# A change to a kernel

A Trainium2 kernel in raw Bass. Each change is traced through the code before it is run; then its result is given, and at the end why.

## The inputs

From the reference program:

~~~python
D_MODEL = 1024
BATCH = 1
SEQ = 512
DEPTH = 1
DEC_BATCH = 8
DEC_SEQ = 1
PAST_LEN = 1024
PAGE_SIZE = 128
H_RET = 8
HD_RET = D_MODEL // 16
RET_CHUNK = 128
RET_THETA = 10000.0
H_NSA = 8
G_NSA = 2
R_NSA = H_NSA // G_NSA
HD_NSA = D_MODEL // 16
CMP_BLK = 64
N_SEL = 16
WINDOW = 512
WIN_QBLK = 128
SEL_QCH = 32
SEL_FORCE = 1.0e4
ROPE_THETA = 500000.0
ROPE_DIMS = HD_NSA // 4
N_MEM = 256
H_MEM = 4
HD_MEM = D_MODEL // 8
PEER_KEYS = 128
PEER_HEADS = 8
PEER_DKEY = 128
PEER_TOPK = 16
PEER_CHUNK = 256
N_EXPERTS = PEER_KEYS * PEER_KEYS
EPS = 1e-6
D_RET = H_RET * HD_RET
D_NSA = H_NSA * HD_NSA
D_MIX = D_RET + D_NSA
D_KV = G_NSA * HD_NSA
D_IN = 4 * D_RET + D_NSA + 6 * D_KV + 3 * H_NSA
kernel_name = 'hymba_retnet_nsa_peer_step'
~~~

The reference program's inputs, by name, type and shape:

~~~text
x_prompt: float32 [1, 512, 1024]
x_sample: float32 [8, 1, 1024]
mem_prompt: float32 [1, 256, 1024]
state_ret: float32 [1, 8, 8, 64, 64]
cache_cmp_k: float32 [1, 80, 2, 128, 64]
cache_cmp_v: float32 [1, 80, 2, 128, 64]
cache_slc_k: float32 [1, 80, 2, 128, 64]
cache_slc_v: float32 [1, 80, 2, 128, 64]
cache_win_k: float32 [1, 8, 2, 512, 64]
cache_win_v: float32 [1, 8, 2, 512, 64]
cache_mem_k: float32 [1, 8, 256, 4, 128]
cache_mem_v: float32 [1, 8, 256, 4, 128]
page_table: int32 [8, 8]
norm_mix_g: float32 [1, 1024]
w_in: float32 [1, 1024, 3352]
ret_gn_g: float32 [1, 512]
cmp_w: float32 [1, 2, 64, 64, 64]
cmp_b: float32 [1, 2, 64]
w_out: float32 [1, 1024, 1024]
norm_mem_g: float32 [1, 1024]
mem_norm_g: float32 [1, 1024]
w_mq: float32 [1, 1024, 512]
w_mk: float32 [1, 1024, 512]
w_mv: float32 [1, 1024, 512]
w_mo: float32 [1, 512, 1024]
norm_ffn_g: float32 [1, 1024]
peer_wq: float32 [1, 1024, 1024]
peer_subkeys: float32 [1, 8, 2, 128, 64]
peer_u: float32 [1, 16384, 1024]
peer_v: float32 [1, 16384, 1024]
norm_final_g: float32 [1024]
~~~

## The kernel

This version passes the check below. Parts that the changes do not touch are left out, as marked.

~~~python
from contextlib import ExitStack
import concourse.bass as bass
from concourse import mybir
ALU = mybir.AluOpType
ACT = mybir.ActivationFunctionType
AX = mybir.AxisListType
F32 = mybir.dt.float32
U32 = mybir.dt.uint32
P = 128
D = 1024
KC = D // P
SEQ = 512
PT = SEQ // P
DB = 8
NT = PT + 1
SAMPLE = PT
H = 8
HD = 64
G = 2
# ... lines 20 to 23 left out
BG = DB * G
# ... lines 25 to 28 left out
TOPK = 16
SLOTS = H * TOPK
D_IN = 4 * 512 + 512 + 6 * P + 3 * H
C_RQ, C_RK, C_RV, C_RG, C_NQ, C_CK, C_CV, C_SK, C_SV, C_WK, C_WV, C_NG = (
    0, 512, 1024, 1536, 2048, 2560, 2688, 2816, 2944, 3072, 3200, 3328)
CHUNKS = [(c, min(512, D_IN - c)) for c in range(0, D_IN, 512)]
EPS = 1e-6
NEG = -1.0e30
RING = 8
TURNS = SLOTS // RING
ROWS = 2 * SLOTS
PE_SLOTS = (1, 4, 7)
V_TURN = [(2 * t + 1) * TURNS for t in range(PT)]
CMP_UNITS = [(0, 0), (0, 1), (1, 0), (1, 1), (0, 2), (1, 2)]
# ... lines 43 to 52 stand in the diff
def rows_of(t):
    return P if t < PT else DB
class Arena:
    def __init__(self, tensor, at, end):
        self.tensor, self.at, self.end = tensor, at, end
    def take(self, *shape):
        n = 1
        for s in shape:
            n *= s
        a = self.at
        self.at += n
        assert self.at <= self.end, (self.at, self.end)
# ... lines 65 to 71 left out
def trunk_kernel(nc, a, c, out):
    with ExitStack() as ctx:
# ... lines 74 to 79 left out
        banks = [ctx.enter_context(nc.psum_tensor(f"bank{i}", [P, 512], F32)) for i in range(8)]
        sc_heads = scratch("sc_heads", (5, DB, 512))
        sc_gates = scratch("sc_gates", (DB, 3 * H))
        sc_cv = scratch("sc_cv", (BG, HD))
# ... lines 84 to 125 left out
        row_idx = sb("row_idx", [P, BG], U32)
# ... lines 127 to 186 left out
        onehot = ar.take(2, TOPK, 16)
        top_v = ar.take(2, TOPK)
        top_f = ar.take(2, TOPK)
        head_v = ar.take(TOPK)
        best_v = ar.take(2, SLOTS)
        best_e = ar.take(SLOTS)
        ab_f = ar.take(2, TOPK)
        pick = ar.take(2, TOPK)
        expert_f = ar.take(SLOTS)
        AREA1, AREA1W = ar.at - x0, XW - (ar.at - x0)
        top_i = sb("top_i", [P, 2, TOPK], U32)
        head_i = sb("head_i", [P, TOPK], U32)
        ab_i = sb("ab_i", [P, 2, TOPK], U32)
        expert = sb("expert", [P, PT, SLOTS], U32)
        expert_s = sb("expert_s", [P, DB], U32)
        cursor = sb("cursor", [P, 2, RING], U32)
        ring = base.part(RING_AT, RING * D).take(RING, D)
        hn_s = base.part(W_BANK, DB * D).take(DB, D)
        ar = base.part(W_BANK, BG * 512)
        key_rows = ar.take(BG, 512)
        val_rows = key_rows
        ar = base.part(W_BANK, BG * 512)
        win_keys = ar.take(BG, 256)
        win_vals = ar.take(BG, 256)
        ar = base.part(W_BANK, BG * 512)
# ... lines 212 to 214 left out
        q_mask = ar.take(BG, 64)
        own_q = ar.take(BG, 64)
# ... lines 217 to 244 left out
        front, back = Group(), Group()
        front.tiles, back.tiles = (0, 1, 2), (3, SAMPLE)
        front.width, back.width = 3 * P, P + DB
        front.at, back.at = {0: 0, 1: P, 2: 2 * P}, {3: 0, SAMPLE: P}
        front.w_out = front.wq = base.part(RING_AT, KC * D).take(KC, D)
        back.w_out = back.wq = base.part(W_BANK, KC * D).take(KC, D)
        front.w_mq, back.w_mq = w_mq1, w_mq2
        front.hnT = base.part(AREA1, AREA1W).take(KC, front.width)
        catT2 = s_all[:, 1, :].rearrange("p (b k r) -> p b k r", b=2, k=KC)
        front.catT = {t: catT2[:, t % 2] for t in front.tiles}
        ar = base.part(NT * D_IN, 3 * D)
        front.qT_m = ar.take(HM, front.width)
        front.oT_m = ar.take(HM, front.width)
        front.qT_p = base.part(NT * D_IN, 3 * D).take(H, front.width)
        probs_at = s_all[:, 0, :].rearrange("p (x b n) -> p x b n", x=4, b=2)
        front.m_probs, front.m_probsT = probs_at[:, 0], probs_at[:, 1]
        ar = base.part(AREA1, AREA1W)
        back.hnT = ar.take(KC, back.width)
        back.catT = {t: back.hnT[:, :, back.at[t]:back.at[t] + rows_of(t)] for t in back.tiles}
        back.qT_p = Arena(arena, ar.at, ar.end).take(H, back.width)
        back.qT_m = ar.take(HM, back.width)
        back.oT_m = ar.take(HM, back.width)
        back.m_probs = ar.take(2, NMEM)
        back.m_probsT = ar.take(2, NMEM)
# ... lines 269 to 331 left out
        key_in = [sem("page_keys_in"), sem("window_keys_in")]
        val_in = [sem("page_values_in"), sem("window_values_in")]
# ... lines 334 to 347 left out
        w_out_in = sem("w_out_in")
        catT_done = sem("catT_done")
        catT_ready = sem("catT_ready")
        out_done = sem("out_done")
        out_added = sem("out_added")
# ... lines 353 to 373 left out
        mo_done = sem("mo_done")
        mo_added = sem("mo_added")
# ... lines 376 to 386 left out
        routed = sem("routed")
# ... lines 388 to 391 left out
        row_in = [sem(f"row_in{k}") for k in range(RING)]
        row_free = [sem(f"row_free{k}") for k in range(RING)]
# ... lines 394 to 429 left out
        def progress(turn):
            for (step, begin), (_, end) in zip(STEP_TURNS, STEP_TURNS[1:]):
                if begin <= turn < end:
                    return step + (turn - begin + 1) / (end - begin + 1)
            return 0 if turn < STEP_TURNS[0][1] else STEP_TURNS[-1][0]
        def advance(steps, last):
            while upcoming.setdefault(steps, 0) <= last:
# ... lines 437 to 440 left out
        def _(sp):
            for t in range(NT):
                src = a["x_prompt"][0, t * P:(t + 1) * P, :] if t < PT else a["x_sample"][:, 0, :]
                sp.dma_start(h[0:rows_of(t), t, :], src).then_inc(x_in, 16)
            for i, name in enumerate(("norm_mix_g", "norm_mem_g", "norm_ffn_g")):
                sp.dma_start(gain[:, i, :], a[name].partition_broadcast(P)).then_inc(consts_in, 16)
            for dst, src in const_loads:
                sp.dma_start(dst[:], src).then_inc(consts_in, 16)
# ... lines 449 to 483 left out
            for name, src in (("s_win_k", "cache_win_k"), ("s_win_v", "cache_win_v")):
                sp.dma_start(out[name][0, :, :, 0:511, :], a[src][0, :, :, 1:512, :]).then_inc(y_stored, 16)
            sp.wait_ge(rows_stored, ROWS_STORED)
            for i, name in enumerate(("p_cmp_k", "p_cmp_v")):
                n = 4 + i
                sp.wait_ge(blkT_done, 8 * (n - 1))
                sp.dma_start(blk_buf[0:BG, n % 2, :], out[name][0, 0].rearrange(
                    "n g (k j) d -> (n g k) (j d)", k=2)).then_inc(own_blk_in[i], 16)
            sp.wait_ge(cmp_ready, 6)
            sp.dma_start(sc_cv, cv_out[0:BG, :]).then_inc(scratch_stored, 16)
            sp.wait_ge(scratch_stored, 16)
            sp.wait_ge(vblk_zero, 1)
            cvr = sc_cv.rearrange("(n g k) d -> g n k d", g=G, k=2)
            for hh in range(H):
                sp.dma_start(c_vblk[hh * 8:hh * 8 + 8, hh * HD:(hh + 1) * HD], cvr[hh // R4]).then_inc(vblk_in, 16)
            sp.wait_ge(state_ready, PT)
# ... lines 500 to 510 stand in the diff
                         a["peer_subkeys"][0].rearrange("h x k d -> k h x d")).then_inc(sub_in, 16)
            sp.dma_start(gain[:, MIX, :], a["norm_final_g"].partition_broadcast(P)).then_inc(fin_gain_in, 16)
            w_mq, w_mo_rows = (a[name].rearrange("(k p) n -> p k n", p=P) for name in ("w_mq", "w_mo"))
            wq = a["peer_wq"].rearrange("(k p) n -> p k n", p=P)
            sp.wait_ge(out_done, 2 * len(front.tiles))
            sp.dma_start(front.w_mq, w_mq).then_inc(mq_in, 16)
            sp.dma_start(front.wq[:, 4:8, :], wq[:, 4:8, :]).then_inc(wq_in, 16)
            sp.wait_ge(mkv_done, 4)
            sp.dma_start(w_mo, w_mo_rows).then_inc(mo_in, 16)
# ... lines 520 to 529 left out
            for i, name in ((S_SK, "s_slc_k"), (S_SV, "s_slc_v")):
                src = out[name][0].rearrange("b g x d -> (b g) x d")
                sp.dma_start(s_rows[0:64, i, :], src.broadcast_to((BG, R4, HD))).then_inc(s_rows_in, 16)
            for i, name in ((S_WK, "s_win_k"), (S_WV, "s_win_v")):
                src = out[name][0].rearrange("b g k d -> (b g) k d")[:, 511:512, :]
                sp.dma_start(s_rows[0:64, i, :], src.broadcast_to((BG, R4, HD))).then_inc(s_rows_in, 16)
            sp.dma_start(col[0:64, 0:3], sc_gates.rearrange("b (h x) -> (b h) x", x=3)).then_inc(s_rows_in, 16)
            sp.wait_ge(ps_done, 4 * len(front.tiles))
            sp.dma_start(own_q[0:64, :, :], c["own_q"]).then_inc(own_in, 16)
            sp.wait_ge(s_oT_done, 1)
            for dst, name, s in ((win_keys, "cache_win_k", key_in[1]), (win_vals, "cache_win_v", val_in[1])):
                sp.dma_start(dst, a[name][0].rearrange("b g (p j) d -> p (b g) (j d)", p=P)).then_inc(s, 16)
# ... lines 542 to 552 left out
            sp.dma_start(back.w_out, w_out).then_inc(w_out_in, 16)
            sp.dma_start(own_m, c["own_m"]).then_inc(own_in, 16)
            sp.wait_ge(out_done, 2 * NT)
# ... lines 556 to 563 left out
            sp.wait_ge(mo_done, 2 * NT)
# ... lines 565 to 570 left out
            for t in range(NT):
                R = rows_of(t)
                sp.wait_ge(y_ready, t + 1)
                dst = out["y_prompt"][0, t * P:(t + 1) * P, :] if t < PT else out["y_sample"][:, 0, :]
                sp.dma_start(dst, hn3[0:R, t, :]).then_inc(y_stored, 16)
# ... lines 576 to 581 left out
        def _(pool):
            pool.wait_ge(idx_ready, 2)
            for i, name in enumerate(("cache_cmp_k", "cache_cmp_v")):
                src = a[name][0].rearrange("n g (k j) d -> (n g k) (j d)", k=2)
                for x in range(2):
                    n = 2 * i + x
                    if n >= 2:
                        pool.wait_ge(blkT_done, 8 * (n - 1))
                    else:
                        pool.wait_ge(proj_done, NT * (len(CHUNKS) - 2 + n))
                    pool.indirect_dma_start(
# ... lines 593 to 611 stand in the diff
                    pool.wait_ge(routed, heads_known)
                    if k:
                        pool.wait_ge(row_free[k], turn)
# ... lines 615 to 632 stand in the diff
                        continue
                    turn0 = (ROWS * t + SLOTS * table) // RING
                    pool.wait_ge(routed, H * (t + 1))
                    with pool.Fori(0, TURNS // 2) as i:
                        for x in range(2):
                            gather_turn(name, t, i * TOPK + x * RING, i * 2 + (turn0 + x), x, H * (t + 1))
            pool.wait_ge(routed, H * NT + 1)
            for x, name in enumerate(("peer_u", "peer_v")):
                for b in range(DB):
                    pool.wait_ge(row_free[b], ROWS * PT // RING + x)
                    gather(name, expert_s[:, b:b + 1], b)
        @block.tensor
        def _(pe):
# ... lines 646 to 651 left out
            def transpose_rows(src, R):
# ... lines 653 to 655 left out
                for half in range(2):
                    bank = claim(half)
                    for q in range(4):
                        k = 4 * half + q
                        ins = pe.transpose(bank[:, q * P:q * P + R], src[0:R, k * P:(k + 1) * P], ident[0:R, 0:R])
# ... lines 661 to 682 left out
            def cmp_products(unit, m):
                kind, x = CMP_UNITS[unit]
                R = P if x < 2 else BG
# ... lines 686 to 697 left out
            for unit, (kind, x) in enumerate(CMP_UNITS):
                R = P if x < 2 else BG
# ... lines 700 to 812 left out
            def output_projection(grp, nth):
                for t in grp.tiles:
# ... lines 815 to 824 left out
                    pe.wait_ge(w_out_in, 16 * nth)
                    pe.wait_ge(catT_ready, 2 * t + 2)
                    for half in range(2):
# ... lines 828 to 830 left out
                        for k in range(KC):
                            ins = pe.matmul(bank[0:R, :], grp.catT[t][:, k, 0:R],
                                            grp.w_out[:, k, half * 512:(half + 1) * 512],
                                            start=(k == 0), stop=(k == KC - 1))
                        ins.then_inc(out_done, 1)
                        freed[b] = (out_added, n + 1)
            def memory_queries(grp, nth):
                for t in grp.tiles:
# ... lines 839 to 875 left out
                ins.then_inc(m_pT_done, 1)
                freed[b] = (m_pT_ready, v + 1)
                if not first:
                    memory_values(grp, v - 1)
                if last:
                    memory_values(grp, v)
            def memory_output(grp, nth):
                pe.wait_ge(mo_in, 16 * nth)
                for t in grp.tiles:
# ... lines 885 to 891 stand in the diff
                                            w_mo[:, hh, half * 512:(half + 1) * 512],
                                            start=(hh == 0), stop=(hh == HM - 1))
                        ins.then_inc(mo_done, 1)
                        freed[b] = (mo_added, n + 1)
            def normed_rowsT(grp):
                for t in grp.tiles:
                    transpose_rows(hn3[:, t, :], rows_of(t))
            def expert_query(grp, nth, hh):
                n = H * (nth - 1) + hh
# ... lines 901 to 953 left out
            units = HM * len(front.tiles)
# ... lines 955 to 963 left out
            for t in front.tiles:
                key_scores_of(front, t)
            def background():
# ... lines 967 to 992 left out
                for kind, nj in enumerate((8, 4)):
                    nc_ = nj // 4
                    keys, vals = ((key_rows, val_rows), (win_keys, win_vals))[kind]
                    pe.wait_ge(key_in[kind], (16 * BG, 16)[kind])
                    for cc in range(nc_):
                        claim(4 + cc)
                    def key_scores(i, gi):
                        bg, cc = divmod(i, nc_)
                        pe.wait_ge(s_keyT_ready, gi + 1)
                        ins = pe.matmul(banks[4 + cc][0:64, :], q_mask[0:HD, bg, :], keyT[0:HD, gi % 2, :],
                                        start=(bg == 0), stop=(bg == BG - 1))
                        return ins
                    for i in range(BG * nc_):
                        bg, cc = divmod(i, nc_)
                        if i and i % 4 == 0:
                            yield 5 + 3 * kind + i / (BG * nc_)
                        bank = claim(gi % 2)
                        for q in range(4):
                            j = 4 * cc + q
                            ins = pe.transpose(bank[0:HD, q * P:(q + 1) * P], keys[:, bg, j * HD:(j + 1) * HD], ident)
# ... lines 1013 to 1017 left out
                    key_scores(BG * nc_ - 1, gi - 1).then_inc(s_sc_done, 1)
# ... lines 1019 to 1029 left out
                    pe.wait_ge(val_in[kind], (16 * BG, 16)[kind])
                    pe.wait_ge(s_pT_ready, 2 + kind)
                    bank = claim(5)
                    for bg in range(BG):
                        for j in range(nj):
                            ins = pe.matmul(bank[0:HD, bg * R4:(bg + 1) * R4], vals[:, bg, j * HD:(j + 1) * HD],
                                            s_probsT[:, j, bg * R4:(bg + 1) * R4], start=(j == 0), stop=(j == nj - 1))
# ... lines 1037 to 1047 left out
                v0 = HM * back.tiles[0]
# ... lines 1049 to 1091 left out
                for b in range(DB):
                    if b == 4:
                        yield 27.5
                    if b % 4 == 0:
                        pe.wait_ge(memkv_in, 16 * (3 + b // 4))
                    for hh in range(HM):
                        cc = hh * DB + b
                        for m in range(2):
                            c0 = m * 512 + hh * P
                            ins = pe.matmul(bank[:, cc:cc + 1], mem_piece[:, b % 4, c0:c0 + P], ms_probsT[:, m, cc:cc + 1],
                                            start=(m == 0), stop=(m == 1))
# ... lines 1103 to 1109 stand in the diff
                normed_rowsT(back)
                for hh in range(H):
                    yield 30 + (hh + 1) / 10
                    expert_query(back, 2, hh)
                yield 31
                pe.wait_ge(qp_ready, 2 * H)
                key_scores_of(back, 3)
                yield STEPS_DONE
            def v_rows(t, turn):
                first = V_TURN[t]
                for j, k in enumerate(PE_SLOTS):
                    pe.wait_ge(row_in[k], 16 * (turn + 1))
                    pe.wait_ge(diag_ready, (TURNS * t + turn - first) * len(PE_SLOTS) + j + 1)
                    for half in range(2):
                        ins = pe.matmul(banks[6 + half][:, :], diag[:, j, :], ring[:, k, half * 512:(half + 1) * 512],
                                        start=(turn == first and j == 0),
                                        stop=(turn == first + TURNS - 1 and j == len(PE_SLOTS) - 1))
# ... lines 1127 to 1133 left out
            for t in range(PT):
# ... lines 1135 to 1138 left out
                for turn in range(V_TURN[t], V_TURN[t] + TURNS):
                    v_rows(t, turn)
                    advance(steps, progress(turn))
# ... lines 1142 to 1147 left out
            for b in range(DB):
                pe.wait_ge(row_in[b], 16 * (ROWS * PT // RING + 2))
# ... lines 1150 to 1154 left out
        def _(act):
            norms = [0]
            order = Order(act, scalar_order)
            def mean_square(x, junk, s=None, v=None):
# ... lines 1159 to 1161 left out
                if s is not None:
# ... lines 1163 to 1169 left out
            def copy_rowsT(dst, c0, R):
                n = copied[0]
                copied[0] += 1
                for half in range(2):
                    act.wait_ge(hnT_done, 2 * n + half + 1)
                    act.activation(dst[:, 4 * half:4 * half + 4, c0:c0 + R],
# ... lines 1176 to 1190 left out
            for unit, (kind, x) in enumerate(CMP_UNITS):
                R = P if x < 2 else BG
# ... lines 1193 to 1196 left out
            for t in range(PT):
                for m in range(7):
                    act.wait_ge(headT_done, 7 * t + m + 1)
                    src = banks[m % 2][0:HD, :].rearrange("p (k r) -> p k r", k=4)
                    if m < 6:
                        dst = (rqT, rkT, nqT)[m // 2][0:HD, 4 * (m % 2):4 * (m % 2) + 4, :]
                    else:
                        dst = kT[0:HD, :, :, t * P:(t + 1) * P].rearrange("p x g r -> p (x g) r")
                    act.activation(dst, src, ACT.Copy, scale=0.125 if m in (4, 5) else 1.0).then_inc(headT_ready, 1)
# ... lines 1206 to 1213 left out
                for u in range(2 * H * t, 2 * H * (t + 1)):
                    kind, hh = divmod(u % 16, H)
                    N = P * (t + 1)
                    if u % 16 == 7:
                        act.wait_ge(gn_var, t + 1)
                        act.activation(gn_r[:, 0:H], gn_v[:, 0:H], ACT.Sqrt, bias=eps_col).then_inc(gn_std, 1)
                    act.wait_ge(max_ready, u + 1)
                    if u >= 3:
                        act.wait_ge(pT_done, u - 2)
# ... lines 1223 to 1230 stand in the diff
                        act.activation(grp.catT[t][:, 4 * half:4 * half + 4, 0:R],
                                       banks[half][:, :].rearrange("p (k r) -> p k r", k=4)[:, :, 0:R],
                                       ACT.Copy).then_inc(catT_ready, 1)
            def tile_norms(grp, s):
                for t in grp.tiles:
                    mean_square(h[0:rows_of(t), t, :], hn3[:, t, :], s, 2 * (t + 1))
            def memory_queries(grp, nth):
                for t in grp.tiles:
                    copy_rowsT(grp.hnT, grp.at[t], rows_of(t))
# ... lines 1240 to 1263 left out
            def normed_rowsT(grp):
                for t in grp.tiles:
# ... lines 1266 to 1270 left out
            def key_scores_of(t):
                R = rows_of(t)
                if t > 2:
                    act.wait_ge(routed, H * (t - 1))
                dst = s_held if t == 2 else s_all[:, t % 2, :]
                for m in range(4):
                    act.wait_ge(ps_done, 4 * t + m + 1)
                    act.activation(dst[0:R, m * 512:(m + 1) * 512], banks[2 + m][0:R, :], ACT.Copy
                                   ).then_inc(ps_ready, 1)
            def expert_weights(t):
                R, n = (P, SLOTS) if t < PT else (DB, DB)
                act.wait_ge(best_shift, t + 1)
                act.activation(best_e[0:R, :], best_e[0:R, :], ACT.Exp).then_inc(best_exp, 1)
                act.wait_ge(gelu_in, t + 1)
# ... lines 1285 to 1294 stand in the diff
            for n in range(4):
                act.wait_ge(mkv_done, n + 1)
                act.activation((mk, mv)[n // 2][:, n % 2, :], banks[(6, 7, 2, 3)[n]][:, :], ACT.Copy).then_inc(mkv_ready, 1)
            for t in range(2):
                act.wait_ge(mkT_done, t + 1)
                act.activation(mkT[:, :, t * P:(t + 1) * P], banks[t][:, :].rearrange("p (k r) -> p k r", k=4),
                               ACT.Copy).then_inc(mkT_ready, 1)
            act.wait_ge(sk_zero, 1)
            for half in range(2):
                act.wait_ge(subT_done, half + 1)
                src = banks[4 + half][:, :].rearrange("p (k r) -> p k r", k=4)
                act.activation(skT[0:64, 4 * half:4 * half + 4, 0:P], src[0:64], ACT.Copy)
                act.activation(skT[64:P, 4 * half:4 * half + 4, P:2 * P], src[64:P], ACT.Copy).then_inc(subT_ready, 1)
            memory_queries(front, 1)
            units = HM * len(front.tiles)
# ... lines 1310 to 1312 left out
            tile_norms(front, mo_added)
# ... lines 1314 to 1316 left out
            for t in front.tiles:
                key_scores_of(t)
            def background():
# ... lines 1320 to 1334 left out
                for kind, nj in enumerate((8, 4)):
                    for i in range(BG * nj // 4):
                        if i and i % 4 == 0:
                            yield 5 + 3 * kind + i / (BG * nj // 4)
# ... lines 1339 to 1345 left out
                                   accum_out=exp_sum[0:64, 0, 1 + kind:2 + kind]).then_inc(s_exp, 1)
                    act.wait_ge(s_pT_done, 2 + kind)
                    act.activation(s_probsT[:, 0:nj, :], banks[2][:, 0:nj * 64].rearrange("p (x r) -> p x r", x=nj),
                                   ACT.Copy).then_inc(s_pT_ready, 1)
                    yield 7 + 3 * kind
                    act.wait_ge(s_oT_done, 1 + kind)
                    act.activation(s_o[0:HD, 0, :], banks[5][0:HD, 0:64], ACT.Copy).then_inc(s_oT_ready, 1)
                    yield 8 + 3 * kind
                yield 14
# ... lines 1355 to 1361 stand in the diff
                act.wait_ge(y_stored, 16 * 6)
                memory_queries(back, 2)
                yield 19
                v0 = HM * back.tiles[0]
                memory_exp(back, v0)
                for v in range(v0, v0 + HM):
                    yield 20 + v - v0
                    memory_unit(back, v, v == v0, v == v0 + HM - 1)
                v = PT * HM
                yield 24
                for g in range(2 * DB):
                    if g:
                        yield 24 + g / (2 * DB)
                    act.wait_ge(m_keyT_done, g + 1)
                    act.activation(mkT_s[:, g % 2, :], banks[g % 2][:, :], ACT.Copy).then_inc(m_keyT_ready, 1)
                yield 25
                act.wait_ge(m_max, v + 1)
                act.activation(ms_probs[0:32, :], banks[2][0:32, 0:NMEM], ACT.Exp, bias=neg_max[0:32, 0:1],
                               accum_out=exp_sum[0:32, 0, 0:1]).then_inc(m_exp, 1)
                yield 27
# ... lines 1382 to 1388 stand in the diff
                yield 28
                tile_norms(back, mo_added)
                yield 30
                normed_rowsT(back)
                for hh in range(H):
                    yield 30 + (hh + 1) / 10
                    expert_query(back, 2, hh)
                yield 31
                key_scores_of(3)
                yield STEPS_DONE
            def v_weights(t, turn):
                for j, k in enumerate(PE_SLOTS):
                    slot = (turn - V_TURN[t]) * RING + k
                    act.wait_ge(row_free[k], turn)
                    act.activation(diag[:, j, :], ident, ACT.Copy, scale=coef[:, slot:slot + 1]).then_inc(diag_ready, 1)
            steps = background()
            for t in range(PT):
                advance(steps, progress(V_TURN[t] - 1))
                expert_weights(t)
                if t == 0:
                    act.wait_ge(routed, H)
# ... lines 1410 to 1413 left out
                for turn in range(V_TURN[t], V_TURN[t] + TURNS):
                    v_weights(t, turn)
                    advance(steps, progress(turn))
# ... lines 1417 to 1422 left out
        def _(dve):
# ... lines 1424 to 1426 left out
            def normed(dst, x, g, s=None, v=None):
# ... lines 1428 to 1433 left out
                if s is not None:
                    dve.wait_ge(s, v)
                return stt(out=dst[0:R, :], in0=x, scalar=r, in1=g[0:R, :], op0=ALU.mult, op1=ALU.mult)
# ... lines 1437 to 1443 left out
            for g in range(G):
                ins = ts(row_idx[:, g:BG:G], page_f[:, 2:10], 32.0, row_add[:, 1 + g:2 + g], ALU.mult, ALU.add)
# ... lines 1446 to 1475 left out
            for unit, (kind, x) in enumerate(CMP_UNITS):
                dve.wait_ge(cmp_done, unit + 1)
                bank = banks[4 + unit % 2]
                if kind == 0:
                    R = P if x < 2 else BG
# ... lines 1481 to 1483 left out
                else:
                    ins = tt(cv_out[0:BG, :], bank[0:BG, 0:HD], cmp_bv[0:BG, :], ALU.add)
# ... lines 1486 to 1510 left out
            for t in range(PT):
# ... lines 1512 to 1567 left out
                    return tt(nsa, nsa, x3, ALU.add)
                pieces = retention_rows()
                for u in range(u0, u0 + 2 * H):
                    if u + 2 < u0 + 2 * H:
                        branch_max(t, u + 2)
                    N = P * (t + 1)
                    dve.wait_ge(pT_done, u + 1)
                    dve.tensor_copy(probsT[:, u % 2, 0:N], banks[3 + u % 2][:, 0:N]).then_inc(pT_ready, 1)
                    if u == u0 + H:
                        order(gated(0))
# ... lines 1578 to 1591 stand in the diff
            def mem_max(v, R=P, b=None):
                dve.wait_ge(m_sc_done, v + 1)
                red(neg_max[0:R, v % 2:v % 2 + 1], banks[v % 2 if b is None else b][0:R, 0:NMEM], AX.X, ALU.max,
                    negate=True).then_inc(m_max, 1)
            def mem_norm(v, dst):
                R = dst.shape[0]
                total = col[0:R, 14 + v % 2:15 + v % 2]
# ... lines 1599 to 1610 stand in the diff
            for v in range(HM * len(front.tiles)):
# ... lines 1612 to 1618 stand in the diff
                row = lambda i: s_rows[0:64, i, :]
                dve.wait_ge(sT_ready, 1)
                dve.wait_ge(own_in, 16)
                tt(q_mask[0:64], own_q[0:64], sqT[0:64, :].unsqueeze(1).broadcast_to((64, BG, 64)), ALU.mult
                   ).then_inc(qmask_ready, 1)
                yield 2
                dve.wait_ge(s_sc_done, 1)
                order(tt(s_scores[0:64, 0:256], banks[1][0:64, 0:256], own_neg[0:64, :], ALU.add))
                red(neg_max[0:64, 0:1], s_scores[0:64, 0:256], AX.X, ALU.max, negate=True).then_inc(s_max, 1)
# ... lines 1628 to 1691 left out
                order(tt(s_prod[0:64], k_d, v_e, ALU.mult))
                yield 14
                stt(out=s_state[0:64].rearrange("p d e -> p (d e)"), in0=s_state[0:64].rearrange("p d e -> p (d e)"),
                    scalar=gamma1[0:64, :], in1=s_prod[0:64].rearrange("p d e -> p (d e)"),
                    op0=ALU.mult, op1=ALU.add).then_inc(s_branch, 1)
                y3 = row(S_Y).unsqueeze(1)
                for _ in group_norm(y3, row(S_U).unsqueeze(1), col[0:64, 9:10], 64, 1, PT):
                    pass
                order(tt(row(S_Y), row(S_Y), gn_rows[0:64, :], ALU.mult))
                order(stt(out=row(S_U), in0=row(S_T), scalar=1.0, in1=row(S_RG), op0=ALU.add, op1=ALU.mult))
# ... lines 1702 to 1708 stand in the diff
                v0 = HM * back.tiles[0]
                mem_max(v0)
                for v in range(v0, v0 + HM):
                    yield 20 + v - v0
                    if v + 1 < v0 + HM:
                        mem_max(v + 1)
                    mem_norm(v, back.m_probs[:, v % 2, :])
                    if v == v0:
                        dve.wait_ge(qm_ready, 2 * HM)
                        dve.wait_ge(own_in, 32)
                        tt(qm_mask.rearrange("p c (h b) -> p c h b", h=HM), own_m.rearrange("p c (h b) -> p c h b", h=HM),
                           back.qT_m[:, :, P:P + DB].unsqueeze(1).broadcast_to((P, 32, HM, DB)), ALU.mult
                           ).then_inc(qmask_ready, 1)
                yield 25
                mem_max(PT * HM, 32, 2)
# ... lines 1724 to 1730 stand in the diff
            def route_head(t, head):
                R = rows_of(t)
                made = [0]
                def step(ins):
                    ins.then_inc(route_step, 1)
                    made[0] += 1
                def step_before(top=False):
                    count = head * ROUTE_STEPS + (ROUTE_STEPS * H * t + made[0])
                    dve.wait_ge(route_step, count)
                    if top and not isinstance(head, int):
                        dve.tensor_copy(waited, eps_col)
                def best16(vals, idx, src):
                    n = src.shape[1]
                    step_before(True)
                    for x in range(n):
                        ins = dve.max(vals[0:R, x, 0:8], src[0:R, x, :])
# ... lines 1747 to 1749 left out
                    for x in range(n):
                        dve.max_index(idx[0:R, x, 0:8], vals[0:R, x, 0:8], src[0:R, x, :])
                        ins = dve.match_replace(src[0:R, x, :], vals[0:R, x, 0:8], src[0:R, x, :], -3.0e38)
# ... lines 1753 to 1755 left out
                    for x in range(n):
                        ins = dve.max(vals[0:R, x, 8:16], src[0:R, x, :])
# ... lines 1758 to 1760 left out
                    for x in range(n):
                        ins = dve.max_index(idx[0:R, x, 8:16], vals[0:R, x, 8:16], src[0:R, x, :])
                    step(ins)
                    yield
                step(dve.tensor_copy(s_head[0:R].rearrange("p x n -> p (x n)"),
                                     s_all[0:R, t % 2, bass.ds(head * 256, 256)]))
# ... lines 1767 to 1770 left out
                step(tt(cand[0:R, :].rearrange("p (i j) -> p i j", i=TOPK),
                        top_v[0:R, 0, :].unsqueeze(2).broadcast_to((R, TOPK, TOPK)),
                        top_v[0:R, 1, :].unsqueeze(1).broadcast_to((R, TOPK, TOPK)), ALU.add))
# ... lines 1774 to 1783 left out
                for x in range(2):
                    ins = tt(onehot[0:R, x], ab_f[0:R, x, :].unsqueeze(2).broadcast_to((R, TOPK, TOPK)),
                             iota16[0:R].unsqueeze(1).broadcast_to((R, TOPK, TOPK)), ALU.is_equal)
# ... lines 1787 to 1789 left out
                for x in range(2):
                    ins = tt(onehot[0:R, x], onehot[0:R, x], top_f[0:R, x, :].unsqueeze(1).broadcast_to((R, TOPK, TOPK)),
# ... lines 1792 to 1800 left out
                assert made[0] == ROUTE_STEPS
                yield
                step_before()
                dve.tensor_copy(best_v[0:R, t % 2, bass.ds(head * TOPK, TOPK)], head_v[0:R, :])
                experts = expert[:, t, :] if t < PT else expert_f
                dve.tensor_copy(experts[0:R, bass.ds(head * TOPK, TOPK)], pick[0:R, 0, :]).then_inc(routed, 1)
            def gates_shifted(t):
                R = rows_of(t)
                b3 = best_v[0:R, t % 2, :].rearrange("p (h k) -> p h k", h=H)
                tt(heads(best_e[0:R, :]), b3, b3[:, :, 0:1].broadcast_to((R, H, TOPK)), ALU.subtract
                   ).then_inc(best_shift, 1)
            def gates_of(t):
# ... lines 1813 to 1816 left out
                return tt(heads(gate_t[0:R, :]), heads(best_e[0:R, :]), wide(col[0:R, 24:32], R, H, TOPK), ALU.mult)
# ... lines 1818 to 1829 left out
            V_SLOTS = [k for k in range(RING) if k not in PE_SLOTS]
            def rows16(t, table, i, route=None, steps=None):
                turn0 = (ROWS * t + SLOTS * table) // RING
                mine = [(x, k) for x in range(2) for k in (V_SLOTS if table else range(RING))]
                parts = 0
                for j, (x, k) in enumerate(mine):
                    turn = i * 2 + (turn0 + x + 1)
                    dve.wait_ge(row_in[k], turn * 16)
                    if table:
                        before = mine[j - 1]
                        dve.wait_ge(row_free[before[1]], i * 2 + (turn0 + before[0] + 1 - (2 if j == 0 else 0)))
                        stt(out=h[:, t, :], in0=ring[:, k, :], scalar=coef[:, bass.ds(i * 16 + (x * RING + k), 1)],
                            in1=h[:, t, :], op0=ALU.mult, op1=ALU.add).then_inc(row_free[k], 1)
                    else:
                        r = x * RING + k
# ... lines 1845 to 1851 stand in the diff
                        advance(steps, progress(turn - 1))
                if not table:
                    dve.wait_ge(row_free[RING - 1], i * 2 + (turn0 + 2))
                    dve.tensor_copy(act_p[:, bass.ds(i * 16, 16)], act_part).then_inc(act_kept, 1)
                    dve.wait_ge(act_kept, i + (8 * t + 1))
            def add_sum(t):
                dve.wait_ge(row_free[RING - 1], ROWS * (t + 1) // RING)
                dve.wait_ge(row_free[V_SLOTS[-1]], ROWS * (t + 1) // RING)
                for half in range(2):
                    hv = h[:, t, half * 512:(half + 1) * 512]
                    tt(hv, hv, banks[6 + half][:, :], ALU.add).then_inc(sum_added, 1)
# ... lines 1863 to 1898 left out
            dve.tensor_copy(expert_s[:, :], banks[0][:, 0:DB]).then_inc(routed, 1)
            dve.wait_ge(hns_in, 16)
            for b in range(DB):
                dve.wait_ge(row_in[b], 16 * (ROWS * PT // RING + 1))
# ... lines 1903 to 1905 left out
            dve.wait_ge(row_free[DB - 1], ROWS * PT // RING + 1)
# ... lines 1907 to 1911 left out
            for half in range(2):
                hv = h[0:DB, SAMPLE, half * 512:(half + 1) * 512]
                ins = tt(hv, hv, banks[6 + half][0:DB, :], ALU.add)
            ins.then_inc(x_done, 1)
            final_norm(SAMPLE)
def shape_constants():
# ... lines 1918 to 1938 left out
    def table(half, theta):
# ... lines 1940 to 1942 left out
    cos, sin = table(32, 10000.0)
    scale = np.array([1.0, HD ** -0.5])[None, None, :, None]
    c["rot_ret"] = np.stack([cos[:, :, None] * scale, sin[:, :, None] * scale], 2).astype(f)
    cos, sin = table(8, 500000.0)
# ... lines 1947 to 1958 left out
    c["own_q"] = np.broadcast_to((np.arange(BG)[:, None] == qs[None, :] // R4)[None], (64, BG, 64)).astype(f)
    c["own_m"] = np.broadcast_to(np.eye(32), (P, 32, 32)).astype(f)
    return {k: np.ascontiguousarray(v) for k, v in c.items()}
_DIRECT = ["x_prompt", "x_sample", "mem_prompt", "state_ret", "cache_cmp_k", "cache_cmp_v", "cache_slc_k",
           "cache_slc_v", "cache_win_k", "cache_win_v", "cache_mem_k", "cache_mem_v", "cmp_w", "peer_subkeys",
           "peer_u", "peer_v", "norm_final_g"]
_LAYER = ["norm_mix_g", "w_in", "w_out", "norm_mem_g", "mem_norm_g", "w_mq", "w_mk", "w_mv", "w_mo", "norm_ffn_g",
# ... lines 1966 to 1975 left out
def kernel(**inputs):
# ... lines 1977 to 1984 left out
    table = np.asarray(inputs["page_table"]).astype(np.int32)
    arrays["page_rows"] = np.concatenate([np.repeat(table.reshape(2, 32), 4, axis=1).T,
                                          np.repeat(table.T, 16, axis=0)], axis=1)
# ... lines 1988 to 2009 left out
~~~

## The check

Each version is built for the chip and then run in the instruction-level simulator with its race detector on. The run must end, and the outputs must be finite and agree with the reference within bounds. A version can fail by a data race, a semaphore race, a deadlock, NaN or inf, wrong values, a read of memory that it has not written, or a refusal by the build. The simulator fills memory that was never written with NaN and refuses most reads of bytes that still belong to an earlier tile.

## Change 1, to the kernel above

~~~diff
--- before.py
+++ after.py
@@ -43,10 +43,10 @@
 SCORE_BANKS = (0, 1, 7)
 ROUTE_STEPS = 16
 VALUES_AT = 5
-STEP_TURNS = ((1, 1), (2, 2), (3, 3), (4, 4), (5, 5), (6, 8), (7, 13), (8, 15), (9, 19), (10, 20), (11, 23),
+STEP_TURNS = ((1, 1), (2, 2), (3, 3), (4, 4), (5, 5), (6, 10), (7, 14), (8, 15), (9, 19), (10, 20), (11, 23),
               (12, 24), (13, 25), (14, 26), (15, 31), (16, 34), (17, 35), (18, 38), (19, 40), (20, 41), (21, 42),
-              (22, 43), (23, 44), (24, 45), (25, 50), (26, 51), (27, 52), (28, 57), (29, 58), (30, 61), (31, 69),
-              (32, 70))
+              (22, 43), (23, 44), (24, 45), (25, 51), (26, 52), (27, 53), (28, 60), (29, 61), (30, 64), (31, 72),
+              (32, 73))
 STEPS_DONE = 99
 GELU_A = 0.044715
 GELU_B = 0.7978845608028654
@@ -500,11 +500,11 @@
             sp.dma_start(out["p_state"][0, 0].rearrange("h d e -> d h e"), state[0:HD, :, :]).then_inc(state_stored, 16)
             sp.wait_ge(cat_ready, PT)
             sp.wait_ge(state_stored, 16)
+            w_out = a["w_out"].rearrange("(k p) n -> p k n", p=P)
+            sp.dma_start(front.w_out, w_out).then_inc(w_out_in, 16)
             for t in range(2):
                 sp.dma_start(mem_x[:, t, :], a["mem_prompt"][0, t * P:(t + 1) * P, :]).then_inc(mem_in, 16)
             sp.dma_start(memn_gain, a["mem_norm_g"].partition_broadcast(P)).then_inc(mem_in, 16)
-            w_out = a["w_out"].rearrange("(k p) n -> p k n", p=P)
-            sp.dma_start(front.w_out, w_out).then_inc(w_out_in, 16)
             for dst, name in ((w_mk, "w_mk"), (w_mv, "w_mv")):
                 sp.dma_start(dst, a[name].rearrange("(k p) n -> p k n", p=P)).then_inc(memw_in, 16)
             sp.dma_start(sub_k.rearrange("p h (x d) -> p h x d", x=2),
@@ -593,19 +593,19 @@
                         out=blk_buf[:, n % 2, :], out_offset=None, in_=src,
                         in_offset=bass.IndirectOffsetOnAxis(ap=blk_idx[:, x:x + 1], axis=0)
                     ).then_inc(blk_in[n % 2], 16)
-            def gather_pages(dst, name, s):
+            def gather_pages(dst, name, s, bg):
                 src = a[name][0].rearrange("n g (q j) d -> (n g q) (j d)", q=16)
-                for bg in range(BG):
-                    pool.indirect_dma_start(
-                        out=dst[:, bg, :], out_offset=None, in_=src,
-                        in_offset=bass.IndirectOffsetOnAxis(ap=row_idx[:, bg:bg + 1], axis=0)).then_inc(s, 16)
+                pool.indirect_dma_start(
+                    out=dst[:, bg, :], out_offset=None, in_=src,
+                    in_offset=bass.IndirectOffsetOnAxis(ap=row_idx[:, bg:bg + 1], axis=0)).then_inc(s, 16)
             pool.wait_ge(mo_done, 2 * len(front.tiles))
-            gather_pages(key_rows, "cache_slc_k", key_in[0])
+            for bg in range(BG):
+                gather_pages(key_rows, "cache_slc_k", key_in[0], bg)
             def gather(name, idx, k):
                 pool.indirect_dma_start(
                     out=ring[:, k, :], out_offset=None, in_=a[name][0],
                     in_offset=bass.IndirectOffsetOnAxis(ap=idx, axis=0)).then_inc(row_in[k], 16)
-            def gather_turn(name, t, slot, turn, x, heads_known):
+            def gather_turn(name, t, slot, turn, x, heads_known, pages=None):
                 pool.wait_ge(row_free[0], turn)
                 pool.tensor_copy(cursor[:, x, :], expert[:, t, bass.ds(slot, RING)]).then_inc(cursor_ready, 1)
                 for k in range(RING):
@@ -615,18 +615,22 @@
                     else:
                         pool.wait_ge(cursor_ready, turn)
                     gather(name, cursor[:, x, k:k + 1], k)
+                    if pages is not None:
+                        gather_pages(val_rows, "cache_slc_v", val_in[0], pages + k)
             pool.wait_ge(routed, 1)
             for k in range(RING):
                 gather("peer_u", expert[:, 0, k:k + 1], k)
             gather_turn("peer_u", 0, RING, 1, 1, 1)
-            for begin, end in ((1, VALUES_AT), (VALUES_AT, H)):
+            for begin, end in ((1, VALUES_AT), (VALUES_AT + 1, H)):
                 with pool.Fori(begin, end) as i:
                     pool.wait_ge(routed, i + 1)
                     for x in range(2):
                         gather_turn("peer_u", 0, i * TOPK + x * RING, i * 2 + x, x, 1)
                 if begin == 1:
                     pool.wait_ge(s_sc_done, 2)
-                    gather_pages(val_rows, "cache_slc_v", val_in[0])
+                    pool.wait_ge(routed, VALUES_AT + 1)
+                    for x in range(2):
+                        gather_turn("peer_u", 0, VALUES_AT * TOPK + x * RING, VALUES_AT * 2 + x, x, 1, x * RING)
             for t in range(PT):
                 for table, name in enumerate(("peer_u", "peer_v")):
                     if t == 0 and table == 0:
@@ -885,7 +889,7 @@
                     R, at = rows_of(t), grp.at[t]
                     for half in range(2):
                         n = 2 * t + half
-                        b = 2 + n % 2
+                        b = 2 + n % 4
                         bank = claim(b)
                         for hh in range(HM):
                             ins = pe.matmul(bank[0:R, :], grp.oT_m[:, hh, at:at + R],
@@ -1103,7 +1107,7 @@
                     if b % 4 == 3:
                         ins.then_inc(m_oT_done, 1)
                 freed[4] = (m_oT_ready, V + 1)
-                yield 27.9
+                yield 27.7
                 pe.wait_ge(m_oT_ready, V + 1)
                 memory_output(back, 2)
                 yield 30
@@ -1223,8 +1227,8 @@
                     act.activation(probs[:, u % 3, 0:N], banks[SCORE_BANKS[u % 3]][:, 0:N], ACT.Exp,
                                    bias=neg_max[:, u % 16:u % 16 + 1],
                                    accum_out=exp_sum[:, kind, hh:hh + 1]).then_inc(exp_ready, 1)
-            def rows_transposed(grp):
-                for t in grp.tiles:
+            def rows_transposed(grp, tiles):
+                for t in tiles:
                     R = rows_of(t)
                     for half in range(2):
                         act.wait_ge(catT_done, 2 * t + half + 1)
@@ -1285,10 +1289,11 @@
                 act.activation(gtmp[:, 0, 0:n], gtmp[:, 0, 0:n], ACT.Tanh, scale=GELU_B).then_inc(gelu_tanh, 1)
             act.wait_ge(cat_ready, PT)
             act.wait_ge(state_stored, 16)
+            rows_transposed(front, (0,))
             act.wait_ge(mem_in, 48)
             for t in range(2):
                 mean_square(mem_x[:, t, :], hn3[:, t, :])
-            rows_transposed(front)
+            rows_transposed(front, (1, 2))
             for t in range(2):
                 copy_rowsT(mT, t * P, P)
             tile_norms(front, out_added)
@@ -1355,7 +1360,7 @@
                 act.wait_ge(gn_var, PT + 1)
                 act.activation(gn_r[0:64, 0:1], gn_v[0:64, 0:1], ACT.Sqrt, bias=eps_col[0:64, :]).then_inc(gn_std, 1)
                 yield 15
-                rows_transposed(back)
+                rows_transposed(back, back.tiles)
                 yield 16
                 tile_norms(back, out_added)
                 yield 18
@@ -1382,7 +1387,7 @@
                 act.wait_ge(m_pT_done, v + 1)
                 act.activation(ms_probsT, banks[3][:, 0:64].rearrange("p (x r) -> p x r", x=2), ACT.Copy
                                ).then_inc(m_pT_ready, 1)
-                yield 27.9
+                yield 27.7
                 act.wait_ge(m_oT_done, v + 2)
                 act.activation(back.oT_m[:, :, P:P + DB], banks[4][:, 0:32].rearrange("p (k r) -> p k r", k=HM), ACT.Copy
                                ).then_inc(m_oT_ready, 1)
@@ -1578,14 +1583,14 @@
                     elif u - u0 < 4 or u > u0 + H:
                         next(pieces, None)
                 gated(1).then_inc(cat_ready, 1)
-            def residual(grp, s, added, bank_of):
+            def residual(grp, s, added):
                 for t in grp.tiles:
                     R = rows_of(t)
                     for half in range(2):
                         n = 2 * t + half
                         dve.wait_ge(s, n + 1)
                         hv = h[0:R, t, half * 512:(half + 1) * 512]
-                        tt(hv, hv, banks[bank_of(n)][0:R, :], ALU.add).then_inc(added, 1)
+                        tt(hv, hv, banks[2 + n % 4][0:R, :], ALU.add).then_inc(added, 1)
             def tile_norms(grp, g):
                 for t in grp.tiles:
                     normed(hn3[:, t, :], h[0:rows_of(t), t, :], gain[:, g, :]).then_inc(hn_ready, 1)
@@ -1599,12 +1604,11 @@
                 dve.wait_ge(m_exp, v + 1)
                 order(dve.reciprocal(total, exp_sum[0:R, 0, v % 2:v % 2 + 1]))
                 ts(dst, dst, total, None, ALU.mult).then_inc(m_norm, 1)
-            out_bank, mo_bank = (lambda n: 2 + n % 4), (lambda n: 2 + n % 2)
             dve.wait_ge(mem_in, 48)
             dve.memset(skT, 0.0).then_inc(sk_zero, 1)
             for t in range(2):
                 normed(hn3[:, t, :], mem_x[:, t, :], memn_gain).then_inc(hn_ready, 1)
-            residual(front, out_done, out_added, out_bank)
+            residual(front, out_done, out_added)
             dve.wait_ge(hnT_done, 2 * (NT + 2))
             tile_norms(front, MEM)
             mem_max(0)
@@ -1612,7 +1616,7 @@
                 if v + 1 < HM * len(front.tiles):
                     mem_max(v + 1)
                 mem_norm(v, front.m_probs[:, v % 2, :])
-            residual(front, mo_done, mo_added, mo_bank)
+            residual(front, mo_done, mo_added)
             tile_norms(front, FFN)
             def background():
                 yield 1
@@ -1702,7 +1706,7 @@
                 stt(out=row(S_Y), in0=row(S_Y), scalar=0.5, in1=row(S_U), op0=ALU.mult, op1=ALU.mult
                     ).then_inc(s_cat_ready, 1)
                 yield 16
-                residual(back, out_done, out_added, out_bank)
+                residual(back, out_done, out_added)
                 yield 17
                 tile_norms(back, MEM)
                 yield 19
@@ -1724,7 +1728,7 @@
                 yield 26
                 mem_norm(PT * HM, ms_probs[0:32, :])
                 yield 28
-                residual(back, mo_done, mo_added, mo_bank)
+                residual(back, mo_done, mo_added)
                 yield 29
                 tile_norms(back, FFN)
                 yield STEPS_DONE
@@ -1845,7 +1849,8 @@
                         dve.tensor_tensor_reduce(out=ring[:, k, :], in0=ring[:, k, :], in1=hn3[:, t, :], scale=1.0,
                                                  scalar=0.0, op0=ALU.mult, op1=ALU.add,
                                                  accum_out=act_part[:, r:r + 1]).then_inc(row_free[k], 1)
-                    while route is not None and parts * len(mine) < (j + 1) * (ROUTE_STEPS + 1):
+                    pace = 2 if t == 0 and table == 0 else 1
+                    while route is not None and parts * len(mine) < (j + 1) * pace * (ROUTE_STEPS + 1):
                         next(route, None)
                         parts += 1
                     if steps is not None and (j + 1 == len(mine) or mine[j + 1][0] > x):
~~~

### Trace

1. The diff, in order.
   - `STEP_TURNS`: step 6 moves from turn 8 to 10 and step 7 from 13 to 14. Steps 25 to 27 move by 1, and steps 28 to 32 by 3.
   - SP issues the `front.w_out` load ahead of the `mem_x` and `memn_gain` loads; semaphores `w_out_in` and `mem_in`.
   - `gather_pages` now handles one `bg`. Keys loop outside it. Values go out one per row gather in the turns of head 5, on `val_in[0]`, into `val_rows`.
   - `memory_output` uses banks `2 + n % 4`, and `residual` reads that formula.
   - Yields of 27.9 become 27.7 on PE and ACT.
   - `rows_transposed` takes a tile list; front tile 0 goes before `mem_in`.
   - `pace` of 2 for routing in t = 0, table 0.

2. Pool coverage. The old loops ran heads 1..4 and 5..7. The new ones run 1..4, an unrolled head 5, and `(VALUES_AT + 1, H)` = 6..7. Head 5 gives slots 80 and 88 with turns 10 and 11, as the loop body would with i = 5. `pages + k` is 0..7, then 8..15, so all `BG` = 16 columns are written once. `val_in[0]` reaches 16*16 = 256, and PE waits `(16 * BG, 16)[kind]` = 256. Only the full total is waited for, so the Trainium skill's warning about partial counts of DMAs sharing a semaphore is not triggered. `cursor_ready` still gains one per turn, and `pages` is always an integer.

3. Does a value page overwrite a key still being read? `val_rows = key_rows`. `pool.wait_ge(s_sc_done, 2)` stands before both new turns, and the second increment is on the last `key_scores` matmul of kind 0. The key transposes come earlier on PE. The Trainium skill states that matmuls complete in program order, so the keys have been consumed.

4. Can Pool now block for ever at `s_sc_done` 2? It has issued turns 0..9, so DVE can consume turns 0..9. `progress(9)` = 5 + 5/6, so DVE runs its background below step 6. PE and ACT call `advance(steps, progress(15))` at tile 0, which is 8 + 1/5, without waiting for DVE turns except through semaphores. PE key scores sit at steps 5 to 5.875 and need `qmask_ready` (DVE step 1), `s_keyT_ready` (ACT) and `key_in[0]` (Pool, already issued).
   The suspicion is that these need DVE step 6, which used to run at turn 8 and now needs turn-10 rows. The printed pattern is keys at 5+3k, softmax near 6+3k, values and output at 7+3k, so DVE step 6 is a consumer of `s_sc_done`. The DVE lines for it are left out; nothing printed makes key scores depend on it.

5. Next, turn 11 and the values. Turn 11 needs `row_free` of 11, so DVE must finish turn 10. At that turn's end DVE advances to `progress(10)` = 6.2, a softmax step that does not need values. Step 7 arrives at turn 14, after both value turns have rows that Pool can issue. PE waiting on `val_in[0]` holds back neither Pool nor DVE turns 10 and 11. No cycle appears.

6. `routed` of 6. Head 5 is routed while DVE does rows of head 4 (turns 8 and 9), already gathered. The old loop waited `routed, i + 1`, the same 6 for i = 5. The inner waits of 1 are weaker and harmless.

7. `pace`. With 16 entries in `mine`, j = 0 takes parts while `parts * 16 < 34`, so 3 parts; j = 7 reaches 17; the final bound is 34. `next(route, None)` after exhaustion does nothing and `parts` still grows, so the Python loop ends. Are consecutive parts safe on DVE? The Trainium skill says a same-engine read after write needs a semaphore. The printed parts after the first call `step_before()`, which waits `route_step` for every earlier step. Back-to-back parts already occurred at j = 0 under pace 1 (0 < 17 and 16 < 17).

8. Memory output banks, front. n = 0..5 gives banks 2, 3, 4, 5, 2, 3. `claim(b)` precedes each, and `freed[b] = (mo_added, n + 1)` follows. n = 4 reuses bank 2 after `mo_added` 1, which DVE produces from `mo_done` 1. DVE reads `banks[2 + n % 4]` with the same n, so both ends agree. Banks 4 and 5 last held other products; their `freed` entries make PE wait in `claim`.

9. Memory output banks, back. Tiles 3 and 4 give n = 6..9, banks 4, 5, 2, 3. Bank 4 held the sample memory outputs: `freed[4] = (m_oT_ready, V + 1)` and an explicit wait on that value precede. Bank 5 was last used by the memory values of `memory_unit` at v = 15, copied by ACT in step 23; its `freed` entry makes PE wait in `claim`. Banks 6 and 7, which `v_rows` uses, are not touched. Later claims of these banks can meet `freed` entries of 7..10, all reached by DVE `residual`. No same-bank access without a wait is visible.

10. Late schedule. Step 27 spans turns 53..59: `progress(56)` = 27.5, `progress(58)` = 27.75, `progress(59)` = 27.875. So 27.7 is met at turn 58 on both PE and ACT. DVE `residual` comes at turn 60, after PE's `mo_done`. DVE advances only after the last slot of a turn, so PE's turn-58 rows are already free to arrive. DVE norms are at 61, inside tile 1 (32..63).
    Step 30 is now turn 64. For tile 2, PE and ACT run `progress(79)` = 32 first, so queries and `key_scores_of(3)` finish before V turn 80. That ACT copy waits `routed` of 16 for tile 1, unrelated to the shift. Whether left-out DVE lines hard-code an unroll end cannot be seen; its last printed step falls at 61.

11. Early front. ACT now waits `catT_done` 1 and 2 before `mem_in`. PE makes these from `cat_ready` rows; `catT2` is written after the same `cat_ready` and `state_stored` waits as before. Could PE, ACT and DVE circle? Tile 2's n = 4 needs bank 2, freed by `out_added` 1. DVE gets there after the memory norms, which need ACT's `mean_square`. ACT reaches it after only tile 0, so it runs. Then ACT serves tiles 1 and 2; tile 1's banks 4 and 5 need no residual. `catT` slot 0 is rewritten for tile 2 after its `catT_done`, a relation the move leaves alone.

12. SP's move of `w_out` keeps the waits `cat_ready` PT and `state_stored` 16 ahead of it, and no wait lay between the moved loads. `mem_in` still totals 48, and the front load still adds 16 to `w_out_in`.

13. Weighing. The riskiest new access is the value pages written over keys between row gathers; `pool.wait_ge(s_sc_done, 2)` closes it. The remaining doubt is a deadlock through left-out DVE steps around step 6. The printed lines support a run that ends with correct values.

Verdict before the run: it passes the check (chance of passing: 84 in 100).

### Result

The version passed the check.

## Why change 1 passed

A near version deadlocked:

~~~text
DeadlockException: Deadlock detected!
simulate(): machine quiescent with 49 timeline(s) still parked — deadlock:
  core 0 I-10431: parked on SemWait { wait: SyncWait { sync_type: semaphore, id: 224, ant_name: Some("row_in2"), wait_mode: sem_ge_imm, wait_value: Some(976), wait_reg: None }, receive_overhead_ns: 11 }
  core 0 I-219: parked on SemWait { wait: SyncWait { sync_type: semaphore, id: 204, ant_name: Some("mo_done"), wait_mode: sem_ge_imm, wait_value: Some(10), wait_reg: None }, receive_overhead_ns: 0 }
[cut]
~~~

From that version to this one (the hunks that bear on the fault; 3 others are left out):

~~~diff
--- before.py
+++ after.py
@@ -890,5 +890,5 @@
                     for half in range(2):
                         n = 2 * t + half
-                        b = 2 + n % 2
+                        b = 2 + n % 4
                         bank = claim(b)
                         for hh in range(HM):
@@ -1591,5 +1591,5 @@
                         dve.wait_ge(s, n + 1)
                         hv = h[0:R, t, half * 512:(half + 1) * 512]
-                        tt(hv, hv, banks[bank_of(n)][0:R, :], ALU.add).then_inc(added, 1)
+                        tt(hv, hv, banks[2 + n % 4][0:R, :], ALU.add).then_inc(added, 1)
             def tile_norms(grp, g):
                 for t in grp.tiles:
@@ -1605,10 +1605,9 @@
                 order(dve.reciprocal(total, exp_sum[0:R, 0, v % 2:v % 2 + 1]))
                 ts(dst, dst, total, None, ALU.mult).then_inc(m_norm, 1)
-            out_bank, mo_bank = (lambda n: 2 + n % 4), (lambda n: 2 + n % 2)
             dve.wait_ge(mem_in, 48)
             dve.memset(skT, 0.0).then_inc(sk_zero, 1)
             for t in range(2):
                 normed(hn3[:, t, :], mem_x[:, t, :], memn_gain).then_inc(hn_ready, 1)
-            residual(front, out_done, out_added, out_bank)
+            residual(front, out_done, out_added)
             dve.wait_ge(hnT_done, 2 * (NT + 2))
             tile_norms(front, MEM)
@@ -1730,5 +1729,5 @@
                 mem_norm(PT * HM, ms_probs[0:32, :])
                 yield 28
-                residual(back, mo_done, mo_added, mo_bank)
+                residual(back, mo_done, mo_added)
                 yield 29
                 tile_norms(back, FFN)
~~~

The riskiest place is the new distance between PE's `memory_output(back, 2)` and DVE's `residual(back, mo_done, mo_added)`. With step 27 over turns 53 to 59, PE meets `yield 27.7` after turn 58 (`progress(58)` = 27.75). DVE's step 28 opens only at the end of turn 60, since `progress(59)` = 27.875.

The line that keeps this right is `b = 2 + n % 4`. The back tiles give n = 6..9 and banks 4, 5, 2, 3, so no `claim` meets an entry `(mo_added, n + 1)` set within that call. PE finishes and returns to `v_rows`.

The near version's `b = 2 + n % 2` gives 2, 3, 2, 3. At n = 8 PE needs `mo_added` 7, which DVE adds only after turn 60. PE is then held before turn 59, slot 1 is not freed, and Pool's gather of turn 60 stops at k = 1.

The message fits: `row_in2` 976 is 16 * 61, turn 60, slot 2, likely DVE after slot 0. `mo_done` 10 is likely SP's `sp.wait_ge(mo_done, 2 * NT)`. The cut message names no PE wait. Before change 1 two banks sufficed: `yield 27.9` and step 28 both came at turn 57. The rule is from the code: claims against the turn schedule.

The trace in hindsight. The forecast was right. One remark in step 2 is false as worded: `pages` is not always an integer. It defaults to `None`, which every call but the two of head 5 leaves, and `if pages is not None` skips the value gather there; the coverage it counts is unaffected.

Steps 9 and 10 hold the deciding facts, banks 4, 5, 2, 3 and turns 58 against 60, but neither joins them: four distinct banks are what lets PE run two turns ahead of DVE's additions. Step 13 instead ranked the value pages behind `s_sc_done` as the riskiest access, so the main risk was passed over.

Steps 4 and 5 rested on left-out DVE lines for step 6, step 8 on left-out `freed` entries of banks 4 and 5, and step 11 on left-out `output_projection` lines. The pass settles the doubt about a deadlock around step 6 in the simulator; a run on a chip is not run.

To carry over. When a schedule change makes a producer's step run turns before its consumer's, count how many PSUM banks the producer fills before it must claim one that only the consumer frees, and check whether the consumer's turn needs the producer to go on.
